# A change to a kernel

A Trainium2 kernel in raw Bass. Each change is traced through the code before it is run; then its result is given, and at the end why.

## The inputs

From the reference program:

~~~python
D_MODEL = 1024
BATCH = 1
SEQ = 1024
DEPTH = 1
CHUNK = 64
LEFT_CHUNKS = 8
BAND = (LEFT_CHUNKS + 1) * CHUNK
ATT_HEADS = 8
ATT_HEAD_DIM = 64
ATT_WIDTH = ATT_HEADS * ATT_HEAD_DIM
MAX_REL_DIST = 128
SGU_CHUNK = 128
SGU_GROUPS = 4
SGU_WIDTH = 512
SGU_GROUP_DIM = SGU_WIDTH // SGU_GROUPS
N_BRANCHES = 2
IN_WIDTH = 3 * ATT_WIDTH + 2 * SGU_WIDTH + N_BRANCHES * D_MODEL
D_FF = -(-(8 * D_MODEL) // (3 * 256)) * 256
EPS = 1e-6
_first_inputs = first_inputs
_narrow_inputs = first_inputs
D_PLE = 256
M_HEADS = 4
M_HEAD_DIM = 128
M_WIDTH = M_HEADS * M_HEAD_DIM
M_CONV = 5
M_CHUNK = 64
N_GATE = 4 * M_HEADS
A_HEADS = 8
A_KV_HEADS = 2
A_HEAD_DIM = 64
A_WIDTH = A_HEADS * A_HEAD_DIM
A_KV_WIDTH = A_KV_HEADS * A_HEAD_DIM
A_GROUP = A_HEADS // A_KV_HEADS
WINDOW = 128
A_BLOCK = 128
MIX_WIDTH = M_WIDTH + A_WIDTH
IN_WIDTH_2 = 4 * M_WIDTH + N_GATE + A_WIDTH + 2 * A_KV_WIDTH
D_FF_2 = ((-(-8 * D_MODEL // 3) + 255) // 256) * 256
ALPHA = (2 * DEPTH) ** 0.25
KW = 16
def setup_inputs(seed=0):
    out = dict(first_inputs(seed))
    for name, value in second_inputs(seed + 1).items():
        if name != "x":
            out[name + "_2"] = value
    for name, value in third_inputs(seed + 2).items():
        if name != "x":
            out[name + "_3"] = value
    return out
def setup_inputs(seed=0):
    import zlib
    import numpy as np
    out = dict(_drawn_inputs(seed))
    spreads = {}
    factors = {'conv_b_2': 35.832}
    for name, (base, spread) in spreads.items():
        noise = np.random.default_rng([zlib.crc32(name.encode()), seed]).standard_normal(out[name].shape)
        drawn = base * np.exp(spread * noise) if base else spread * noise
        out[name] = __import__('jax').numpy.asarray(drawn.astype(out[name].dtype))
    for name, factor in factors.items():
        out[name] = (out[name] * factor).astype(out[name].dtype)
    return out
~~~

## The kernel

This version passes the check below. Parts that the changes do not touch are left out, as marked.

~~~python
from contextlib import ExitStack, contextmanager
import numpy as np
import concourse.bass as bass
from concourse import mybir
F32 = mybir.dt.float32
F32R = mybir.dt.float32r
ALU = mybir.AluOpType
ACT = mybir.ActivationFunctionType
P = 128
TOK = 1024
HALF = 512
D = 1024
KT = D // P
TT = TOK // P
# ... lines 15 to 21 left out
class Turns:
    def __init__(self, engine):
        self.engine, self.base, self.per, self.reg, self.start = engine, {}, {}, None, {}
        self.turn = self.block = 0
    def count(self, name):
        n = self.base.get(name, 0)
        return n if self.reg is None or not self.per.get(name) else self.reg * self.per[name] + n
    def next(self, name):
        self.base[name] = self.base.get(name, 0) + 1
        return self.count(name)
# ... lines 32 to 34 left out
    def loop(self, times, **per):
        first, turn, block = dict(self.base), self.turn, self.block
# ... lines 37 to 45 left out
class Chain:
    def __init__(self, engine, sem):
        self.engine, self.sem, self.n, self.waited = engine, sem, 0, 0
    def link(self, instruction):
        instruction.then_inc(self.sem, 1)
        self.n += 1
        return instruction
    def sync(self):
        if self.n > self.waited:
            self.engine.wait_ge(self.sem, self.n)
            self.waited = self.n
    def reset(self):
        self.sync()
        if self.n:
            self.engine.sem_clear(self.sem)
        self.n = self.waited = 0
PARAMS = [("norm_mix", 8), ("b_gate", 16), ("norm_ffn", 8), ("norm_final", 8),
          ("heads", 52), ("gate_b", 1), ("sink", 8),
          ("ln1_g", 8), ("ln1_b", 8), ("ln2_g", 8), ("ln2_b", 8),
          ("ln3_g", 8), ("glu", 136), ("b_z", 4), ("cln_g", 4), ("cln_b", 4),
          ("pw_b", 4), ("gn_conv", 4), ("pairs", 20), ("final_g", 8),
          ("eps6", 1), ("eps5", 1)]
# ... lines 68 to 75 left out
HEAD_PAR = 2 * (TAPS + 1) + 1
FFN_TILES = 22
FFN_PAIRS = FFN_TILES // 2
# ... lines 79 to 84 stand in the diff
REACH = CONV_TAPS // 2
GLU_PAR = CONV_TAPS + 3
TAPS_BY_GLU = 12
# ... lines 88 to 91 left out
def keys_1(p):
    first = max(0, p - 4)
    return first * P, (p + 1 - first) * P, ATT_BIAS_1 - (p + 1 - first) * P
def keys_2(p):
    first, last = max(0, p - 1), min(TT - 1, p + 1)
    return first * P, (last + 1 - first) * P, (first - p + 1) * P
# ... lines 98 to 101 left out
def mixer_program(nc, x_t, blocks, n_blocks, params, consts, bias_1, bias_2, bias_3, sgu_rows, sgu_w, p_t,
                  out_t):
    with ExitStack() as ctx:
        def at(name, kib, shape, dtype=F32):
            return nc.alloc_sbuf_tensor_at(name, shape, dtype, offset=RESERVED + int(kib * 1024))
        ctx.enter_context(nc.sbuf_tensor("arena", [P, 52 * 1024 - 256], F32))
        raw = at("raw", 0, [P, 2, 1024])
        w_hi = at("w_hi", 8, [P, 2, 8, P], F32R)
        w_lo = at("w_lo", 16, [P, 2, 8, P], F32R)
# ... lines 111 to 115 left out
        ident = at("ident", 202.125, [P, P])
        mean_w = at("mean_w", 202.625, [P, P])
# ... lines 118 to 166 left out
        before = at("before", 193.75, [64, TT])
# ... lines 168 to 180 left out
        local = attention_buffers("local_", 120, 151, 182.25, 3 * P)
        local.q_t = at("local_queries", 124, [P, TOK])
        local.k_t = conv_in[:, 1, 4:TOK + 4]
# ... lines 184 to 192 stand in the diff
            q_t=at("near_q_t", 140.625, [P, TOK]), k_t=at("near_k_t", 144.625, [P, TOK]),
            v_tok=at("near_v_tok", 148.625, [P, TT, P]), v_t=at("near_v_t", 156.625, [P, TOK]),
            scores=at("near_scores", 164.625, [P, 2, 2, 384]), probs=at("near_probs", 152.625, [P, 2, 2, 384]),
# ... lines 196 to 201 left out
        q_bias = at("q_bias", 203.6875, [P, HEAD_PAIRS])
# ... lines 203 to 206 left out
        z_conv = [at(f"z_conv{j}", kib, [P, TOK])[:, :] for j, kib in enumerate((140.625, 144.625, 148.625, 188.625))]
        conv_rstd = at("conv_rstd", 160.625, [P, TOK])
        conv_square = at("conv_square", 164.625, [P, 2, TOK])
        c_hi = [at(f"c_hi{j}", kib, [P, TOK], F32R)[:, :] for j, kib in enumerate((164.625, 168.625, 156.625, 192.625))]
# ... lines 211 to 217 left out
        acc_all = ctx.enter_context(nc.psum_tensor("acc", [P, 4 * TOK], F32))
        acc = [acc_all[:, s * TOK:(s + 1) * TOK] for s in range(2)]
        turned = [acc_all[:, 2 * TOK + b * HALF:2 * TOK + (b + 1) * HALF] for b in range(3)]
        att_out = acc_all[:, 2 * TOK + 3 * HALF:4 * TOK]
        def sem(name):
            return ctx.enter_context(nc.semaphore(name))
        raw_in = [sem("raw_in0"), sem("raw_in1")]
        hi_split, w_split, w_used = sem("hi_split"), sem("w_split"), sem("w_used")
        acc_full = [sem("acc_full0"), sem("acc_full1")]
        acc_free = [sem("acc_free0"), sem("acc_free1")]
        x_in = [sem(f"x_in{k}") for k in range(KT)]
        const_in, x_back, bias_in, sgu_in = sem("const_in"), sem("x_back"), sem("bias_in"), sem("sgu_in")
        mask_in, p_in, group_in, stored = sem("mask_in"), sem("p_in"), sem("group_in"), sem("stored")
        rows_ready, hi_ready, lo_ready = sem("rows_ready"), sem("hi_ready"), sem("lo_ready")
        squared, square_used = sem("squared"), sem("square_used")
        sum_ready, centred = sem("sum_ready"), sem("centred")
        exp_done, p_ready, first_scored = sem("exp_done"), sem("p_ready"), sem("first_scored")
        turned_full, turned_copied, pv_done = sem("turned_full"), sem("turned_copied"), sem("pv_done")
        zero_ready, sgu_w_ready = sem("zero_ready"), sem("sgu_w_ready")
        var_ready, std_ready, ln_ready = sem("var_ready"), sem("std_ready"), sem("ln_ready")
        rows_done, soft_ready, cols_ready = sem("rows_done"), sem("soft_ready"), sem("cols_ready")
        ends_in, cols_made, cols_exp, chunk_full = sem("ends_in"), sem("cols_made"), sem("cols_exp"), sem("chunk_full")
        k_made, v_made, past_full, past_made = sem("k_made"), sem("v_made"), sem("past_full"), sem("past_made")
        q_exp = sem("q_exp")
        head_ready, r_out, r_in = sem("head_ready"), sem("r_out"), sem("r_in")
        conv_summed, conv_ready = sem("conv_summed"), sem("conv_ready")
# ... lines 244 to 249 stand in the diff
            return par[:, COL[name] + k:COL[name] + k + 1]
        block = ctx.enter_context(nc.Block())
        def claim(e, t):
            s = t.turn % 2
            if t.some(f"acc{s}"):
                e.wait_ge(acc_free[s], t.count(f"acc{s}"))
            return s
        def await_acc(e, t):
            s = t.turn % 2
            e.wait_ge(acc_full[s], t.next(f"acc{s}"))
            t.turn += 1
            return s
        def pass_acc(t, turns=1):
            for _ in range(turns):
                t.next(f"acc{t.turn % 2}")
                t.turn += 1
# ... lines 266 to 268 left out
        def take_block(pe, t):
            pe.wait_ge(w_split, t.next("block"))
            t.block += 1
            return (t.block - 1) % 2
# ... lines 273 to 275 left out
        def product(pe, t, pieces, fresh, parts_from=None):
            s = claim(pe, t)
            last = len(pieces) - 1
            for n, (slot, tile, hi, lo) in enumerate(pieces):
                if parts_from is not None:
                    pe.wait_ge(lo_ready, parts_from + n + 1)
                for m, (w, part) in enumerate(((w_hi, hi), (w_hi, lo), (w_lo, hi))):
                    for half in range(2):
                        c = slice(half * HALF, (half + 1) * HALF)
                        ins = pe.matmul(acc[s][:, c], w[:, slot, tile, :], part[:, c],
                                        start=(n == 0 and m == 0), stop=(n == last and m == 2))
                        if fresh and n == 0 and m == 0 and half == 0:
                            ins.then_inc(w_used, 1)
            ins.then_inc(acc_full[s], 1)
            t.next(f"acc{s}")
            t.turn += 1
        def feature_block(pe, t, parts_from=None):
            slot = take_block(pe, t)
            product(pe, t, [(slot, k, x_hi[:, k, :], x_lo[:, k, :]) for k in range(KT)], True, parts_from)
        def block_part(pe, t, slot, s, first, after):
            for k in range(first, after):
                for m, (w, part) in enumerate(((w_hi, x_hi), (w_hi, x_lo), (w_lo, x_hi))):
                    for half in range(2):
# ... lines 299 to 301 left out
                        if k == 0 and m == 0 and half == 0:
                            ins.then_inc(w_used, 1)
            if after == KT:
                ins.then_inc(acc_full[s], 1)
        def feature_pair(pe, t, parts_from):
# ... lines 307 to 311 left out
            def tile_of(b, k):
                for m, (w, part) in enumerate(((w_hi, x_hi), (w_hi, x_lo), (w_lo, x_hi))):
                    for half in range(2):
                        c = slice(half * HALF, (half + 1) * HALF)
                        ins = pe.matmul(acc[accs[b]][:, c], w[:, slots[b], k, :], part[:, k, c],
                                        start=(k == 0 and m == 0), stop=(k == KT - 1 and m == 2))
                        if (b, k, m, half) in ((0, 0, 0, 0), (1, KT - 1 - PAIR_LAG, 0, 0)):
                            ins.then_inc(w_used, 1)
# ... lines 320 to 330 left out
        def skip_block(pe, t):
            slot, s = take_block(pe, t), claim(pe, t)
            pe.matmul(acc[s][:, 0:P], w_hi[:, slot, 0, :], x_hi[:, 0, 0:P], start=True, stop=True).then_inc(w_used, 1)
        def turn_tiles(pe, t, source):
            s = claim(pe, t)
            for i in range(TT):
# ... lines 337 to 348 stand in the diff
                pe.wait_ge(squared, t.next("squared"))
                for half in range(2):
                    c = slice(half * HALF, (half + 1) * HALF)
                    ins = pe.matmul(acc[s][:, c], mean_w[:, :], square[:, k % 2, c],
# ... lines 353 to 358 left out
        def split_hi(act, t, source, hi):
            act.activation(hi, source, ACT.Copy).then_inc(hi_ready, 1)
            t.next("hi_ready")
        def split_lo(dve, t, source, hi, lo):
            dve.wait_ge(hi_ready, t.next("hi_ready"))
            dve.tensor_tensor(lo, source, hi.bitcast(F32), ALU.subtract).then_inc(lo_ready, 1)
            t.next("lo_ready")
        def mean_of_sum(pe, t):
            pe.wait_ge(sum_ready, t.next("sum_ready"))
            s = claim(pe, t)
            for half in range(2):
                c = slice(half * HALF, (half + 1) * HALF)
                ins = pe.matmul(acc[s][:, c], mean_w[:, :], rstd[:, c], start=True, stop=True)
            ins.then_inc(acc_full[s], 1)
            take_turn(pe, t)
# ... lines 374 to 389 stand in the diff
                    t.next("squared")
        def inverse_root(act, ch, out, source, eps, scale=1.0):
            ch.link(act.activation(out, source, ACT.Ln, bias=col(eps), scale=scale))
# ... lines 393 to 398 left out
        def square_to_sum(act, t, k):
            if k == 2 or k >= 4:
                t.next("square_used")
            if k >= 2:
                act.wait_ge(square_used, t.count("square_used"))
            act.activation(square[:, k % 2, :], h[:, k, :], ACT.Square).then_inc(squared, 1)
# ... lines 405 to 413 stand in the diff
                    else:
# ... lines 415 to 420 stand in the diff
                    act.wait_ge(hi_ready, t.count("hi_ready"))
                first = not rows and not t.some("acc0")
                for k in range(KT):
                    if first:
                        act.wait_ge(x_in[k], 16)
                    if rows:
                        s = t.turn % 2
                        pass_acc(t)
                        act.wait_ge(acc_free[s], t.count(f"acc{s}"))
# ... lines 430 to 435 stand in the diff
                if mode == "out":
                    act.dma_start(out_t[k * P:(k + 1) * P, :], out_rows[:, k, :]).then_inc(stored, 16)
                    continue
                if mode == "hold":
                    squares(act, t, k, row, col(beta, k))
                    if k % 2 == 0:
                        act.activation(h[:, k, :], row, ACT.Identity, bias=col(beta, k)).then_inc(hi_ready, 1)
# ... lines 443 to 446 left out
                if beta is not None:
                    ch.link(act.activation(row, row, ACT.Identity, bias=col(beta, k)))
                    ch.sync()
                if mode == "keep":
                    ch.link(act.activation(h[:, k, :], row, ACT.Copy, scale=ALPHA))
                split_hi(act, t, row, x_hi[:, k, :])
                t.next("lo_ready")
            if mode in ("split", "keep"):
                act.wait_ge(lo_ready, t.count("lo_ready"))
        def sum_tiles(dve, t, ch, centre, rows):
            for k in range(KT + 1):
                if rows and k < KT:
                    s = await_acc(dve, t)
# ... lines 460 to 463 left out
                if not centre:
# ... lines 465 to 467 left out
                if centre and rows:
                    done = t.turn - 1 if k == KT else t.turn - 2
                    dve.wait_ge(acc_free[done % 2], t.count(f"acc{done % 2}"))
                if j > 1:
                    ch.sync()
                    if not centre:
                        dve.wait_ge(square_used, t.count("square_used"))
                new = h[:, j, :] if centre else square[:, j % 2, :]
                old = rstd[:, :] if j > 1 else h[:, 0, :] if centre else square[:, 0, :]
# ... lines 477 to 479 left out
                elif centre:
                    ch.link(ins)
# ... lines 482 to 488 stand in the diff
                s = await_acc(dve, t)
                for k in range(KT):
                    t.next("squared")
                    if k < KT - 1:
                        t.next("square_used")
                    ins = dve.tensor_tensor(h[:, k, :], h[:, k, :], acc[s], ALU.subtract)
# ... lines 495 to 500 stand in the diff
                    if k >= 2 and k % 2 == 0 and mode == "hold":
                        dve.wait_ge(hi_ready, t.next("hi_ready"))
                    if k >= 3 and k % 2 and mode == "hold":
                        ch.sync()
                    if k >= 2 and mode in ("split", "keep"):
                        dve.wait_ge(lo_ready, t.count("lo_ready"))
                    row = out_rows[:, k, :] if mode == "out" else normed[:, k % 2, :]
                    dve.scalar_tensor_tensor(out=row, in0=h[:, k, :], scalar=col(gain, k), in1=rstd[:, :],
                                             op0=ALU.mult, op1=ALU.mult).then_inc(rows_ready, 1)
                if k >= 1 and mode == "hold":
                    made = t.next("squared")
                    if k < KT:
                        t.next("square_used")
# ... lines 514 to 519 stand in the diff
                dve.wait_ge(hi_ready, t.next("hi_ready"))
                ch.sync()
        def expect_parts(t, n):
# ... lines 523 to 526 left out
            return before
        def await_parts(pe, t, n):
            for _ in range(n):
# ... lines 530 to 536 stand in the diff
            def score(p):
                first, count, _ = keys(p)
                if joint:
                    s = claim(pe, t)
                    take_turn(pe, t)
                    for side in range(2):
                        ins = pe.matmul(acc[s][:, side * HALF:side * HALF + count],
                                        a.q_t[rows_of(side), p * P:(p + 1) * P],
                                        a.k_t[rows_of(side), first:first + count], start=True, stop=True)
# ... lines 546 to 548 left out
                for _ in range(2):
                    slots.append(claim(pe, t))
                    take_turn(pe, t)
                for c0 in range(0, count, 512):
                    c1 = min(count, c0 + 512)
                    for side in range(2):
                        ins = pe.matmul(acc[slots[side]][:, c0:c1], a.q_t[rows_of(side), p * P:(p + 1) * P],
                                        a.k_t[rows_of(side), first + c0:first + c1], start=True, stop=True)
                        if c1 == count:
                            ins.then_inc(acc_full[slots[side]], 1)
            def turn_probs(p):
                count = keys(p)[1]
# ... lines 561 to 571 left out
                if count > HALF:
# ... lines 573 to 575 left out
            def weigh_values(p):
                first, count, _ = keys(p)
                tiles = -(-count // P)
                if p == TT - 1:
                    for _ in range(3 if count > HALF else 2):
                        pe.wait_ge(turned_copied, t.next("turned_copied"))
                for c in range(tiles):
                    w = min(P, count - c * P)
                    for side in range(2):
                        ins = pe.matmul(att_out[rows_of(side), p % 4 * P:(p % 4 + 1) * P],
                                        a.v_tok[0:w, first // P + c, rows_of(side)],
# ... lines 587 to 591 left out
            for n in range(TT + 2):
                if n + ahead < TT:
                    score(n + ahead)
                if n == TT and next_block:
# ... lines 596 to 601 stand in the diff
                    if n == TT + 1 and next_block:
                        block_part(pe, t, slot, s, 3, 4)
                    weigh_values(n - 2)
            if next_block:
                block_part(pe, t, slot, s, 4, KT)
        def joint_vector(dve, t, ch, a, keys, limits, sink):
            def take_scores(p):
                _, count, bias_at = keys(p)
                own, s = 8 * (p % 2), await_acc(dve, t)
                for side in range(2):
                    ins = dve.tensor_tensor_reduce(
                        out=a.scores[:, p % 2, side, sink:sink + count],
                        in0=acc[s][:, side * HALF:side * HALF + count],
# ... lines 615 to 618 left out
            def norm_probs(p):
                count, own = keys(p)[1], 8 * (p % 2)
# ... lines 621 to 633 left out
        def att_vector(dve, t, ch, a, keys):
            def take_scores(p):
                _, count, bias_at = keys(p)
                slots = [await_acc(dve, t) for _ in range(2)]
# ... lines 638 to 660 left out
        def att_scalar(act, t, ch, a, keys, joint=False, sink=0, bias=None, by_columns=False):
# ... lines 662 to 717 left out
        def add_row(dve, t, j):
            s = await_acc(dve, t)
            dve.tensor_tensor(h[:, j, :], h[:, j, :], acc[s], ALU.add).then_inc(acc_free[s], 1)
        def add_rows(dve, t, ch):
            for j in range(KT):
                add_row(dve, t, j)
# ... lines 724 to 727 left out
        def qkv_scalar(act, t, a):
            for dst, scale in ((a.v_t[:, :], 1.0), (a.q_t[:, :], 0.125),
                               (a.v_tok[:, :, :].rearrange("p a b -> p (a b)"), 1.0), (a.k_t[:, :], 1.0)):
                s = await_acc(act, t)
                act.activation(dst, acc[s], ACT.Copy, scale=scale).then_inc(acc_free[s], 1)
# ... lines 733 to 764 left out
        def sgu_tensor(pe, t):
# ... lines 766 to 787 left out
            await_parts(pe, t, SGU_TILES)
# ... lines 789 to 793 left out
        def take_gate(act, t, branch):
            s = await_acc(act, t)
            act.activation(gate[:, branch, :], acc[s], ACT.Sigmoid, bias=small[:, 56 + branch:57 + branch])\
               .then_inc(acc_free[s], 1)
        def sgu_scalar(act, t, ch):
            act.wait_ge(lo_ready, t.count("lo_ready"))
            act.dma_start(sgu_par[:, :, :], sgu_rows.rearrange("r n -> (r n)").partition_broadcast(P)).then_inc(sgu_in, 16)
            for pair in range(2):
                for q in range(2):
                    s = await_acc(act, t)
                    act.activation(vs_t[:, q, :], acc[s], ACT.Gelu_apprx_tanh).then_inc(acc_free[s], 1)
                for j in (2 * pair, 2 * pair + 1):
                    s = await_acc(act, t)
# ... lines 807 to 811 left out
            for j in range(SGU_TILES):
                s = await_acc(act, t)
# ... lines 814 to 826 left out
        def sgu_vector(dve, t, ch):
# ... lines 828 to 849 left out
            for g in range(SGU_TILES):
                if g == 2:
                    pass_acc(t)
                s = await_acc(dve, t)
# ... lines 854 to 866 left out
        def merge_branches_tensor(pe, t):
            slot = take_block(pe, t)
            product(pe, t, [(slot, k, att_hi[:, k, :], att_lo[:, k, :]) for k in range(4)], True)
            product(pe, t, [(slot, 4 + k, sgu_hi[:, k, :], sgu_lo[:, k, :]) for k in range(4)], False)
        def merge_rows_tensor(pe, t):
            await_parts(pe, t, 1)
# ... lines 873 to 898 left out
        def merge_branches_vector(dve, t, ch):
            for branch in range(2):
                s = await_acc(dve, t)
# ... lines 902 to 913 left out
        def ffn_tensor(pe, t):
# ... lines 915 to 917 left out
            with t.loop(FFN_PAIRS - 1, acc0=6, acc1=6, block=6, hi_ready=2, lo_ready=2):
                feature_block(pe, t)
                await_parts(pe, t, 2)
# ... lines 921 to 924 left out
            await_parts(pe, t, 2)
            row_block(pe, t, [(hid_hi[:, k, :], hid_lo[:, k, :]) for k in range(2)])
        def hidden_scalar(act, t, rows):
            for k in range(2):
                s = await_acc(act, t)
# ... lines 930 to 943 left out
        def hidden_vector(dve, t, ch, rows):
            for k in range(2):
# ... lines 946 to 951 left out
                s = await_acc(dve, t)
# ... lines 953 to 973 left out
        def conv_input(act, t, part):
            s = await_acc(act, t)
            act.activation(conv_in[:, part, 4:TOK + 4], acc[s], ACT.Copy).then_inc(acc_free[s], 1)
        def take_value(act, t):
            s = await_acc(act, t)
            act.activation(vm_t[:, :], acc[s], ACT.Copy).then_inc(acc_free[s], 1)
        def gates_scalar(act, t, ch):
            act.dma_start(masks[:, :, :], consts[:, 2 * P:4 * P].rearrange("p (a b) -> p a b", b=P)).then_inc(mask_in, 16)
            s = await_acc(act, t)
# ... lines 983 to 995 left out
            s = await_acc(act, t)
# ... lines 997 to 1088 left out
        def mix_rows(pe, t):
            await_parts(pe, t, 1)
# ... lines 1091 to 1097 left out
        def head_tensor(pe, t, head):
# ... lines 1099 to 1155 left out
            slot, s = take_block(pe, t), claim(pe, t)
            take_turn(pe, t)
            parts = (0, 0, 2, 4, KT) if head else (0, 4, 6, 7, KT)
# ... lines 1159 to 1168 left out
        def head_scalar(act, t, ch, head):
            def conv_silu(head, part):
                if part == 0:
                    act.wait_ge(head_ready, head + 1)
                act.wait_ge(conv_summed, 2 * head + part + 1)
# ... lines 1174 to 1176 left out
            def output_gate():
                s = await_acc(act, t)
# ... lines 1179 to 1183 left out
            def take_values():
                act.wait_ge(chunk_full, 2 * head + 2)
                act.activation(v_one[:, :, 0:P], NUM[0].rearrange("p (a b) -> p a b", b=P), ACT.Copy).then_inc(v_made, 1)
# ... lines 1187 to 1232 left out
        def head_vector(dve, t, ch, head, taken):
# ... lines 1234 to 1251 left out
            for way in range(2):
                rows = chunks(w_own[:, way, :])
# ... lines 1254 to 1256 left out
            for way in range(2):
                rows = chunks(w_own[:, way, :])
# ... lines 1259 to 1281 left out
            s = await_acc(dve, t)
# ... lines 1283 to 1347 left out
        def window_tensor(pe, t):
            turn_tiles(pe, t, conv_in[:, 0, 4:TOK + 4])
            feature_block(pe, t)
            mix_rows(pe, t)
            for n in range(HEAD_PAIRS):
                if n:
                    await_parts(pe, t, 1)
# ... lines 1355 to 1364 stand in the diff
        def window_scalar(act, t, ch):
            split_mix(act, t)
            s = await_acc(act, t)
            act.activation(local.v_tok[:, :, :].rearrange("p a b -> p (a b)"), acc[s], ACT.Copy).then_inc(acc_free[s], 1)
            for n in range(HEAD_PAIRS):
# ... lines 1370 to 1378 stand in the diff
            ch.link(dve.tensor_scalar(small[:, 40:48], par[:, COL["sink"]:COL["sink"] + 8], -1.0, None, ALU.mult))
            ch.sync()
# ... lines 1381 to 1387 stand in the diff
                ch.sync()
                joint_vector(dve, t, ch, local, keys_2, [small[:, 40 + 2 * n + side:41 + 2 * n + side] for side in range(2)],
# ... lines 1390 to 1411 stand in the diff
                    if not first:
                        act.wait_ge(ple_used, t.next("ple_used"))
                    s = await_acc(act, t)
                    act.activation(ple_gate[:, q, :], acc[s], ACT.Sigmoid).then_inc(acc_free[s], 1)
            gates(True)
# ... lines 1417 to 1427 stand in the diff
                pass_acc(t)
                dve.wait_ge(acc_free[s], t.count(f"acc{s}"))
                ch.link(dve.tensor_tensor(ple_gate[:, n % 2, :], ple_gate[:, n % 2, :], ple[:, n, :], ALU.mult))
# ... lines 1431 to 1440 left out
        STAT = [acc_all[:, 2 * TOK:3 * TOK], acc_all[:, 3 * TOK:4 * TOK]]
# ... lines 1442 to 1446 left out
        def glu_scalar(act, t, ch):
            act.dma_start(group_w[:, :], consts[:, 4 * P:5 * P]).then_inc(group_in, 16)
            for j in range(CONV_TILES):
                if j >= 2:
                    act.wait_ge(acc_free[(t.turn + 1) % 2], t.count(f"acc{(t.turn + 1) % 2}"))
                s = await_acc(act, t)
# ... lines 1453 to 1470 left out
        def glu_vector(dve, t, ch):
# ... lines 1472 to 1475 left out
            for j in range(CONV_TILES):
# ... lines 1477 to 1479 left out
                s = await_acc(dve, t)
# ... lines 1481 to 1496 left out
        def near_rows(pe, t):
            await_parts(pe, t, 1)
# ... lines 1499 to 1512 left out
        def conv_tensor(pe, t):
# ... lines 1514 to 1522 left out
            slot, s = take_block(pe, t), claim(pe, t)
# ... lines 1524 to 1538 left out
            await_parts(pe, t, CONV_TILES)
            for b in range(CONV_TILES // 2):
                slot = take_block(pe, t)
# ... lines 1542 to 1548 left out
            await_parts(pe, t, CONV_TILES)
            row_block(pe, t, [(g_hi[:, k, :], g_lo[:, k, :]) for k in range(CONV_TILES)])
        def near_scalar(act, t, ch):
            def take(dst, func, scale=1.0, bias=0.0):
                s = await_acc(act, t)
                act.activation(dst, acc[s], func, scale=scale, bias=bias).then_inc(acc_free[s], 1)
            def take_by_columns(dst, func, scale=1.0, bias=0.0):
                s = await_acc(act, t)
# ... lines 1557 to 1587 left out
        def conv_scalar(act, t, ch):
            def take_z(j):
                s = await_acc(act, t)
                act.activation(z_conv[j], acc[s], ACT.Silu, bias=col("b_z", j)).then_inc(acc_free[s], 1)
            def take_y(g):
                s = await_acc(act, t)
# ... lines 1594 to 1596 left out
            def take_log(use, bank, out, eps="eps6", scale=1.0):
                act.wait_ge(stat_full, use + 1)
                act.activation(out, STAT[bank], ACT.Ln, bias=col(eps), scale=scale).then_inc(stat_free, 1)
# ... lines 1600 to 1669 left out
        def conv_vector(dve, t, ch):
# ... lines 1671 to 1695 left out
            def part(g):
# ... lines 1697 to 1713 left out
        def _(sp):
            sp.dma_start(raw[:, 0, :], blocks[0]).then_inc(raw_in[0], 16)
            sp.dma_start(raw[:, 1, :], blocks[1]).then_inc(raw_in[1], 16)
            with sp.Fori(1, n_blocks // 2) as i:
                for slot in range(2):
                    sp.wait_ge(w_split, 2 * i - 1 + slot)
                    sp.dma_start(raw[:, slot, :], blocks[bass.ds(2 * i + slot, 1)].rearrange("a p n -> p (a n)"))\
                      .then_inc(raw_in[slot], 16)
        @block.gpsimd
        def _(pool):
# ... lines 1724 to 1729 left out
            def split_block(slot):
                whole = raw[:, slot, :]
                hi = w_hi[:, slot, :, :].rearrange("p a b -> p (a b)")
                pool.tensor_tensor(hi, whole, nothing, ALU.add).then_inc(hi_split, 1)
                return whole, hi, w_lo[:, slot, :, :].rearrange("p a b -> p (a b)")
            for b in range(2):
                pool.wait_ge(raw_in[b], 16)
                whole, hi, lo = split_block(b)
                pool.wait_ge(hi_split, b + 1)
                pool.tensor_tensor(lo, whole, hi.bitcast(F32), ALU.subtract).then_inc(w_split, 1)
            with pool.Fori(1, n_blocks // 2) as i:
                for slot in range(2):
                    pool.wait_ge(w_used, 2 * i + slot)
                    pool.wait_ge(raw_in[slot], 16 * i + 16)
                    whole, hi, lo = split_block(slot)
                    pool.wait_ge(hi_split, 2 * i + slot + 1)
                    pool.tensor_tensor(lo, whole, hi.bitcast(F32), ALU.subtract).then_inc(w_split, 1)
        @block.tensor
        def _(pe):
# ... lines 1749 to 1751 left out
            norm_tensor(pe, t, (34, 30))
            att1_tensor(pe, t)
            sgu_tensor(pe, t)
            merge_tensor(pe, t)
            norm_tensor(pe, t, (20, 30))
            ffn_tensor(pe, t)
# ... lines 1758 to 1765 stand in the diff
            norm_tensor(pe, t, (26, 30), held=True)
            glu_tensor(pe, t)
            near_tensor(pe, t)
            conv_tensor(pe, t)
            norm_tensor(pe, t, (14, 0))
        @block.scalar
        def _(act):
            t, ch = Turns(act), Chain(act, s_chain)
            act.dma_start(par[:, :], params).then_inc(const_in, 16)
            act.dma_start(ident[:, :], consts[:, 0:P]).then_inc(const_in, 16)
            act.dma_start(mean_w[:, :], consts[:, P:2 * P]).then_inc(const_in, 16)
# ... lines 1777 to 1780 left out
            norm_scalar(act, t, ch, "split")
# ... lines 1782 to 1784 left out
            norm_scalar(act, t, ch, "split", rows=True)
            ffn_scalar(act, t, ch)
            norm_scalar(act, t, ch, "keep", rows=True)
# ... lines 1788 to 1794 stand in the diff
            norm_scalar(act, t, ch, "hold", centre=True, eps="eps5", beta="ln2_b")
            norm_scalar(act, t, ch, "split", summed=True)
            glu_scalar(act, t, ch)
            near_scalar(act, t, ch)
            conv_scalar(act, t, ch)
            norm_scalar(act, t, ch, "out", rows=True)
            act.wait_ge(stored, 16 * KT)
        @block.vector
        def _(dve):
            t, ch = Turns(dve), Chain(dve, v_chain)
            dve.wait_ge(const_in, 48)
            norm_vector(dve, t, ch, "split", "norm_mix")
# ... lines 1807 to 1809 left out
            norm_vector(dve, t, ch, "split", "norm_ffn", rows=True)
            ffn_vector(dve, t, ch)
            norm_vector(dve, t, ch, "keep", "norm_final", rows=True)
# ... lines 1813 to 1819 stand in the diff
            norm_vector(dve, t, ch, "hold", "ln2_g", centre=True, summed=True, beta="ln2_b")
            norm_vector(dve, t, ch, "split", "ln3_g", summed=True)
            glu_vector(dve, t, ch)
            near_vector(dve, t, ch)
            conv_vector(dve, t, ch)
            norm_vector(dve, t, ch, "out", "final_g", rows=True)
# ... lines 1826 to 1829 left out
def row_blocks(w, k, n=1):
    parts = w[k * P:(k + n) * P].reshape(n, P, KT, P).transpose(1, 2, 0, 3)
    return [parts[:, g * (KT // n):(g + 1) * (KT // n)].reshape(P, KT, P) for g in range(n)]
def ffn_blocks(w_in, w_out):
    hidden = w_in.shape[1] // 2 // P
    for i in range(hidden // 2 + 1):
        columns = [c for k in (2 * i, 2 * i + 1) if k < hidden for c in (k, hidden + k)]
        rows = row_blocks(w_out, 2 * i - 2, 2) if i else []
        yield from [column_block(w_in, c) for c in columns[:1]] + rows + [column_block(w_in, c) for c in columns[1:]]
def first_blocks(w_in, w_br_att, w_br_sgu, w_out, w_ffn_in, w_ffn_out):
    for hp in range(HEAD_PAIRS):
        for group in (2, 0, 1):
            yield column_block(w_in, 4 * group + hp)
# ... lines 1843 to 1845 left out
    for n in range(KT + 1):
        if n < KT:
            yield column_block(w_in, 20 + n)
            yield column_block(w_in, 28 + n)
        if n:
            yield from row_blocks(w_out, n - 1)
        if n < KT:
            both = np.concatenate([w_br_att, w_br_sgu])[:, n * P:(n + 1) * P]
            yield both.reshape(KT, P, P).transpose(1, 0, 2)
    yield from ffn_blocks(w_ffn_in, w_ffn_out)
# ... lines 1856 to 1860 left out
def second_blocks(w_in, w_out, w_ffn_in, w_ffn_out, w_ple_gate, w_ple_proj):
    gates, a_q, a_k = 2048, 2064, 2576
    yield column_block(spread_gates(w_in[:, gates:a_q]), 0)
    yield column_block(w_in, 0)
    yield column_block(w_in, 4)
    for head in range(M_HEADS):
        yield column_block(w_in, 8 + head)
        if head:
            yield from row_blocks(w_out, head - 1)
        following = [column_block(w_in, head + 1), column_block(w_in, 4 + head + 1)] if head < M_HEADS - 1 \
            else [column_block(w_in[:, a_k:], 1), column_block(w_in[:, a_k:], 0)]
        out_gate = column_block(w_in, 12 + head)
# ... lines 1873 to 1887 stand in the diff
    for j in range(CONV_TILES):
        yield column_block(w_in, 4 + j)
        yield column_block(w_in, j)
    yield column_block(w_in, 20)
    for pair in range(HEAD_PAIRS):
        for group in (12, 16, 24):
            yield column_block(w_in, group + pair)
        if pair:
            yield from row_blocks(w_out, 4 + pair - 1)
        yield column_block(w_in, 21 + pair if pair < HEAD_PAIRS - 1 else 8)
    for j in range(1, CONV_TILES):
        yield column_block(w_in, 8 + j)
    for b in range(2):
        yield pw_w[:, 2 * b * P:(2 * b + 2) * P].reshape(4, P, 2, P).transpose(1, 2, 0, 3).reshape(P, KT, P)
    yield from row_blocks(w_out, 4 + HEAD_PAIRS - 1)
    yield from row_blocks(w_out, 0, 4)
def near_bias(rpb):
    table = np.full((HEADS, P, N_BIAS_3), NEG, np.float32)
    for p in (0, 1, TT - 1):
        first, count, at = BIAS_3[p]
        q, k = p * P + np.arange(P)[:, None], first + np.arange(count)[None, :]
# ... lines 1909 to 1992 left out
~~~

## The check

Each version is built for the chip and then run in the instruction-level simulator with its race detector on. The run must end, and the outputs must be finite and agree with the reference within bounds. A version can fail by a data race, a semaphore race, a deadlock, NaN or inf, wrong values, a read of memory that it has not written, or a refusal by the build. The simulator fills memory that was never written with NaN and refuses most reads of bytes that still belong to an earlier tile. The race detector takes semaphore waits and drains, with what follows from them, as order. Queue order serves between TensorE's matmuls and transposes, except in the row-tile case below; on another engine it does not order a compute instruction's write after an earlier compute instruction's read, whatever the distance. It also counts as data races, when nothing orders them, two engines on one PSUM bank and 32-partition quadrant, reads included; two matmuls from different row tiles of one tiling mode into one bank and quadrant; and two Pool instructions in which different Q7 cores both read or both write the same 16 partitions, the cores being counted from each operand's start partition. A wait on an engine's compute instruction covers its earlier compute instructions. Most reads of SBUF or PSUM bytes last written under another tensor's name are refused, padding included.

## Change 1, to the kernel above

~~~diff
--- before.py
+++ after.py
@@ -79,6 +79,7 @@
 ATT_BIAS_1 = 640
 HEADS = 8
 HEAD_PAIRS = HEADS // 2
+PLE_PARTS = 2 * KT
 SGU_TILES = 4
 CONV_TILES = 4
 CONV_TAPS = 31
@@ -184,9 +185,9 @@
         local.scores = at("window_scores", 190, [P, 2, 2, 392])
         att2_hi = at("att2_hi", 161, [P, TOK], F32R)
         att2_lo = at("att2_lo", 165, [P, TOK], F32R)
-        p_rows = at("p_rows", 120, [P, 2, TOK])
-        p_hi = at("p_hi", 176, [P, 2, TOK], F32R)
-        p_lo = at("p_lo", 184, [P, 2, TOK], F32R)
+        p_hi = at("p_hi", 72, [P, 2, TOK], F32R)
+        p_rows = at("p_rows", 80, [P, 2, TOK])
+        p_lo = at("p_lo", 80, [P, 2, TOK], F32R)
         ple = at("ple", 144, [P, KT, TOK])
         ple_gate = at("ple_gate", 120, [P, 2, TOK])
         near = Buffers(
@@ -244,6 +245,7 @@
         args_ready, w_exp = sem("args_ready"), sem("w_exp")
         num_full, num_free, h_ready = sem("num_full"), sem("num_free"), sem("h_ready")
         ple_used, conv_done = sem("ple_used"), sem("conv_done")
+        ple_full, ple_taken, ple_moved = sem("ple_full"), sem("ple_taken"), sem("ple_moved")
         stat_full, stat_free = sem("stat_full"), sem("stat_free")
         v_chain, s_chain = sem("v_chain"), sem("s_chain")
         def col(name, k=0):
@@ -337,12 +339,13 @@
                 ins = pe.transpose(acc[s][:, i * P:(i + 1) * P], source[:, i * P:(i + 1) * P], ident[:, :])
             ins.then_inc(acc_full[s], 1)
             take_turn(pe, t)
-        def row_block(pe, t, operands):
+        def row_block(pe, t, operands, release=True):
             n = len(operands)
             for _ in range(n):
                 slot = take_block(pe, t)
                 for j in range(KT // n):
-                    product(pe, t, [(slot, j * n + k, hi, lo) for k, (hi, lo) in enumerate(operands)], j == 0)
+                    product(pe, t, [(slot, j * n + k, hi, lo) for k, (hi, lo) in enumerate(operands)],
+                            release and j == 0)
         def sum_squares(pe, t, tiles=KT, weights=None):
             s = claim(pe, t)
             for k in range(tiles):
@@ -374,16 +377,64 @@
         def keep_clock(pe, n):
             for _ in range(n):
                 pe.matmul(acc_all[:, 2 * TOK:2 * TOK + P], mean_w[:, :], ident[:, :], start=True, stop=True)
-        def norm_tensor(pe, t, idle, centre=False, held=False):
+        def release_blocks(pe, n):
+            pe.matmul(acc_all[:, 2 * TOK:2 * TOK + P], mean_w[:, :], ident[:, :], start=True, stop=True).then_inc(w_used, n)
+        ple_banks = [acc_all[:, (4 + b) * HALF:(5 + b) * HALF] for b in (2, 0, 1, 3)]
+        def ple_parts(pe, slot, first, after):
+            for i in range(first, after):
+                if 4 <= i < 12:
+                    pe.wait_ge(ple_taken, i - 3)
+                elif 12 <= i < 15:
+                    pe.wait_ge(ple_moved, i - 11)
+                elif i == 15:
+                    pe.wait_ge(ple_taken, 9)
+                c = slice(i % 2 * HALF, (i % 2 + 1) * HALF)
+                for k in range(2):
+                    for m, (w, part) in enumerate(((w_hi, p_hi), (w_hi, p_lo), (w_lo, p_hi))):
+                        ins = pe.matmul(ple_banks[i % 4], w[:, slot, i // 2 % 4 * 2 + k, :], part[:, k, c],
+                                        start=(k == 0 and m == 0), stop=(k == 1 and m == 2))
+                ins.then_inc(ple_full, 1)
+        def ple_beside_norm(pe, t, slot):
+            def parts(stage):
+                if stage == 0:
+                    ple_parts(pe, slot, 3, 6)
+                elif stage == 1:
+                    ple_parts(pe, slot, 6, 8)
+                    release_blocks(pe, 2)
+                else:
+                    ple_parts(pe, take_block(pe, t), 8, 16)
+            return parts
+        def take_ple(act, first, after):
+            for i in range(first, after):
+                act.wait_ge(ple_full, i + 1)
+                act.activation(ple[:, i // 2, i % 2 * HALF:(i % 2 + 1) * HALF], ple_banks[i % 4], ACT.Copy)\
+                   .then_inc(ple_taken, 1)
+        def take_ple_beside_norm(act):
+            def parts(stage):
+                first, after = ((3, 6), (6, 8), (11, 12))[stage]
+                take_ple(act, first, after)
+            return parts
+        def move_ple(dve):
+            for i in range(8, 11):
+                dve.wait_ge(ple_full, i + 1)
+                dve.tensor_copy(ple[:, i // 2, i % 2 * HALF:(i % 2 + 1) * HALF], ple_banks[i % 4])\
+                   .then_inc(ple_moved, 1)
+        def norm_tensor(pe, t, idle, centre=False, held=False, beside=None):
+            if beside is not None:
+                beside(0)
             keep_clock(pe, idle[0])
             if held:
                 sum_squares(pe, t)
                 keep_clock(pe, idle[1])
                 return
             mean_of_sum(pe, t)
+            if beside is not None:
+                beside(1)
             keep_clock(pe, idle[1])
             if centre:
                 sum_squares(pe, t)
+                if beside is not None:
+                    beside(2)
                 keep_clock(pe, idle[2])
             else:
                 for _ in range(KT):
@@ -405,9 +456,11 @@
             if k == KT - 1:
                 t.next("square_used")
         def norm_scalar(act, t, ch, mode, centre=False, rows=False, eps="eps6", beta=None,
-                        summed=False):
+                        summed=False, beside=None):
             if centre:
                 pass_acc(t, KT + 1 if rows else 1)
+                if beside is not None:
+                    beside(0)
                 for k in range(KT):
                     if k < KT - 1:
                         act.wait_ge(centred, t.next("centred"))
@@ -415,6 +468,8 @@
                         act.wait_ge(acc_free[(t.turn - 1) % 2], t.count(f"acc{(t.turn - 1) % 2}"))
                     squares(act, t, k, h[:, k, :])
                 t.next("square_used")
+                if beside is not None:
+                    beside(1)
             elif not summed:
                 if not rows and t.some("acc0"):
                     await_all_taken(act, t)
@@ -430,6 +485,8 @@
                     square_to_sum(act, t, k)
             s = await_acc(act, t)
             inverse_root(act, ch, rstd[:, :], acc[s], eps).then_inc(acc_free[s], 1)
+            if beside is not None:
+                beside(2)
             for k in range(KT):
                 row = normed[:, k % 2, :]
                 act.wait_ge(rows_ready, t.next("rows_ready"))
@@ -482,7 +539,7 @@
                 else:
                     ins.then_inc(square_used, 1)
                     t.next("square_used")
-        def norm_vector(dve, t, ch, mode, gain, centre=False, rows=False, summed=False, beta=None):
+        def norm_vector(dve, t, ch, mode, gain, centre=False, rows=False, summed=False, beta=None, beside=None):
             if not summed:
                 sum_tiles(dve, t, ch, centre, rows)
             if centre:
@@ -495,6 +552,8 @@
                     ins.then_inc(centred if k < KT - 1 else acc_free[s], 1)
             s = t.turn % 2
             pass_acc(t)
+            if beside is not None:
+                beside()
             dve.wait_ge(acc_free[s], t.count(f"acc{s}"))
             for k in range(KT + 1):
                 if k < KT:
@@ -514,6 +573,8 @@
                     if k % 2 == 0:
                         dve.wait_ge(squared, made)
                         ch.link(dve.tensor_scalar(h[:, k - 1, :], normed[:, 1, :], col(beta, k - 1), None, ALU.add))
+                if beside is not None and k - 1 == KT // 2:
+                    dve.wait_ge(ple_full, PLE_PARTS)
                 if k >= 1 and mode in ("split", "keep"):
                     split_lo(dve, t, normed[:, (k - 1) % 2, :], x_hi[:, k - 1, :], x_lo[:, k - 1, :])
             if mode == "hold":
@@ -530,7 +591,7 @@
                 t.next("hi_ready")
                 t.next("lo_ready")
             pe.wait_ge(lo_ready, t.count("lo_ready"))
-        def att_tensor(pe, t, a, keys, next_block=True, joint=False, sink=0):
+        def att_tensor(pe, t, a, keys, next_block=True, joint=False, sink=0, beside=None):
             ahead = 1 if joint else 0
             def rows_of(side):
                 return slice(64 * side, 64 * side + 64)
@@ -596,6 +657,8 @@
                     slot, s = take_block(pe, t), claim(pe, t)
                     take_turn(pe, t)
                     block_part(pe, t, slot, s, 0, 3)
+                if n == TT and beside is not None:
+                    beside()
                 if 1 <= n <= TT:
                     turn_probs(n - 1)
                 if n >= 2:
@@ -1355,10 +1418,17 @@
                     row_block(pe, t, [(att2_hi[:, :], att2_lo[:, :])])
                 else:
                     await_all_taken(pe, t)
-                att_tensor(pe, t, local, keys_2, next_block=n < HEAD_PAIRS - 1, joint=True, sink=1)
-            keep_clock(pe, 12)
+                if n < HEAD_PAIRS - 1:
+                    att_tensor(pe, t, local, keys_2, joint=True, sink=1)
+            release_blocks(pe, 1)
+            await_parts(pe, t, 2)
+            slot = take_block(pe, t)
+            att_tensor(pe, t, local, keys_2, next_block=False, joint=True, sink=1,
+                       beside=lambda: ple_parts(pe, slot, 0, 1))
+            ple_parts(pe, slot, 1, 3)
             await_parts(pe, t, 1)
-            row_block(pe, t, [(att2_hi[:, :], att2_lo[:, :])])
+            row_block(pe, t, [(att2_hi[:, :], att2_lo[:, :])], release=False)
+            return slot
         def take_total(act, t, ch, a, hi):
             split_hi(act, t, a.total[:, :], hi)
             t.next("lo_ready")
@@ -1370,9 +1440,17 @@
                 act.dma_start(local.bias[:, :, 0:3 * P], bias_2[n]).then_inc(bias_in, 16)
                 s = await_acc(act, t)
                 act.activation(local.q_t[:, :], acc[s], ACT.Copy, scale=0.125).then_inc(acc_free[s], 1)
+                if n == HEAD_PAIRS - 1:
+                    act.dma_start(p_rows[:, :, :], p_t.rearrange("(k p) n -> p k n", p=P)).then_inc(p_in, 16)
+                    act.wait_ge(p_in, 16)
+                    for k in range(2):
+                        split_hi(act, t, p_rows[:, k, :], p_hi[:, k, :])
+                        t.next("lo_ready")
                 pass_acc(t, KT)
                 att_scalar(act, t, ch, local, keys_2, joint=True, sink=1)
                 take_total(act, t, ch, local, att2_hi[:, :])
+            act.wait_ge(lo_ready, t.count("lo_ready"))
+            take_ple(act, 0, 3)
         def window_vector(dve, t, ch):
             pass_acc(t, 2)
             add_rows(dve, t, ch)
@@ -1381,7 +1459,11 @@
             for n in range(HEAD_PAIRS):
                 if n:
                     pass_acc(t)
-                    add_rows(dve, t, ch)
+                    for j in range(KT):
+                        add_row(dve, t, j)
+                        if n == HEAD_PAIRS - 1 and j == 3:
+                            for k in range(2):
+                                split_lo(dve, t, p_rows[:, k, :], p_hi[:, k, :], p_lo[:, k, :])
                 dve.wait_ge(bias_in, t.next("bias_in") * 16)
                 ch.link(dve.tensor_copy(local.scores[:, :, :, 0],
                                         small[:, 40 + 2 * n:42 + 2 * n].unsqueeze(1).to_broadcast([P, 2, 2])))
@@ -1390,22 +1472,10 @@
                              1)
                 split_lo(dve, t, local.total[:, :], att2_hi[:, :], att2_lo[:, :])
         def ple_tensor(pe, t):
-            keep_clock(pe, 14)
-            await_parts(pe, t, 2)
-            row_block(pe, t, [(p_hi[:, k, :], p_lo[:, k, :]) for k in range(2)])
             with t.loop(KT // 2, acc0=1, acc1=1, block=2):
                 feature_block(pe, t)
                 feature_block(pe, t)
         def ple_scalar(act, t, ch):
-            act.wait_ge(lo_ready, t.count("lo_ready"))
-            act.dma_start(p_rows[:, :, :], p_t.rearrange("(k p) n -> p k n", p=P)).then_inc(p_in, 16)
-            act.wait_ge(p_in, 16)
-            for k in range(2):
-                split_hi(act, t, p_rows[:, k, :], p_hi[:, k, :])
-                t.next("lo_ready")
-            for n in range(KT):
-                s = await_acc(act, t)
-                act.activation(ple[:, n, :], acc[s], ACT.Copy).then_inc(acc_free[s], 1)
             act.wait_ge(lo_ready, t.count("lo_ready"))
             def gates(first):
                 for q in range(2):
@@ -1417,11 +1487,8 @@
             with t.loop(KT // 2 - 1, acc0=1, acc1=1, ple_used=2):
                 gates(False)
         def ple_vector(dve, t, ch):
-            for k in range(2):
-                split_lo(dve, t, p_rows[:, k, :], p_hi[:, k, :], p_lo[:, k, :])
-            pass_acc(t, KT)
-            for s in range(2):
-                dve.wait_ge(acc_free[s], t.count(f"acc{s}"))
+            dve.wait_ge(ple_taken, PLE_PARTS - 3)
+            dve.wait_ge(ple_moved, 3)
             ch.reset()
             for n in range(KT):
                 s = t.turn % 2
@@ -1758,8 +1825,8 @@
             norm_tensor(pe, t, (16, 34))
             gates_tensor(pe, t)
             mlstm_tensor(pe, t)
-            window_tensor(pe, t)
-            norm_tensor(pe, t, (20, 9, 38), centre=True)
+            slot = window_tensor(pe, t)
+            norm_tensor(pe, t, (2, 0, 0), centre=True, beside=ple_beside_norm(pe, t, slot))
             ffn_tensor(pe, t)
             ple_tensor(pe, t)
             norm_tensor(pe, t, (20, 9, 0), centre=True)
@@ -1788,7 +1855,9 @@
             gates_scalar(act, t, ch)
             mlstm_scalar(act, t, ch)
             window_scalar(act, t, ch)
-            norm_scalar(act, t, ch, "keep", centre=True, rows=True, eps="eps5", beta="ln1_b")
+            norm_scalar(act, t, ch, "keep", centre=True, rows=True, eps="eps5", beta="ln1_b",
+                        beside=take_ple_beside_norm(act))
+            take_ple(act, 12, 16)
             ffn_scalar(act, t, ch)
             pass_acc(t, KT)
             ple_scalar(act, t, ch)
@@ -1813,7 +1882,7 @@
             gates_vector(dve, t, ch)
             mlstm_vector(dve, t, ch)
             window_vector(dve, t, ch)
-            norm_vector(dve, t, ch, "keep", "ln1_g", centre=True, rows=True)
+            norm_vector(dve, t, ch, "keep", "ln1_g", centre=True, rows=True, beside=lambda: move_ple(dve))
             ffn_vector(dve, t, ch)
             add_rows(dve, t, ch)
             ple_vector(dve, t, ch)
@@ -1873,15 +1942,18 @@
         yield from (following[0], out_gate, following[1]) if head else (out_gate, *following)
     q_heads = w_in[:, a_q:a_k].reshape(D, 2, 4, 64)
     out_heads = w_out[512:].reshape(2, 4, 64, D)
+    ple_blocks = row_blocks(w_ple_proj, 0, 2)
     for n in range(HEAD_PAIRS + 1):
         if n < HEAD_PAIRS:
             yield column_block(q_heads[:, :, n].reshape(D, P), 0)
         if n == 0:
             yield from row_blocks(w_out, M_HEADS - 1)
+        if n == HEAD_PAIRS:
+            yield ple_blocks[0]
         if n:
             yield from row_blocks(out_heads[:, n - 1].reshape(P, D), 0)
+    yield ple_blocks[1]
     yield from ffn_blocks(w_ffn_in, w_ffn_out)
-    yield from row_blocks(w_ple_proj, 0, 2)
     for n in range(KT):
         yield column_block(w_ple_gate, n)
 def third_blocks(w_in, pw_w, w_out):
~~~

### Trace

1. Diff hunks, in order.
- PLE_PARTS = 16.
- p_hi moves to 72 KiB. p_rows and p_lo both move to 80 KiB.
- Three new semaphores: ple_full, ple_taken, ple_moved.
- row_block gains release, which can suppress its w_used increment.
- release_blocks adds a dummy matmul that increments w_used by n.
- ple_banks, ple_parts, take_ple and move_ple compute the projection in 16 half-tiles in the upper PSUM half. ple_beside_norm splits them around the norm.
- norm_tensor, norm_scalar and norm_vector gain beside hooks. norm_vector also waits for ple_full at k-1 == 4.
- att_tensor gains beside at n == TT.
- window_tensor, window_scalar and window_vector load and split p in the last head pair, and start parts 0 to 2.
- ple_tensor, ple_scalar and ple_vector lose the old projection. ple_vector waits for 13 taken and 3 moved.
- The main programs pass the hooks, with idle counts (2, 0, 0).
- The host order puts ple_blocks[0] before the last row block and ple_blocks[1] after it.

2. SBUF names. Act's split_hi reads p_rows[k] after `act.wait_ge(p_in, 16)`. DVE then writes p_lo[k] over the same 4 KiB with equal element addresses, after the hi_ready wait. Does p_lo[0] damage p_rows[1]? No: tile 0 is 80 to 84 KiB and tile 1 is 84 to 88. Later readers use p_hi and p_lo by name. Other owners of 72 to 88 KiB stand in omitted lines, so that part stays undecided.

3. Weight slots. Pool reloads block b once w_used reaches b, that is, once block b-1 has started. Before the last attention `release_blocks(pe, 1)` stands in for the start of the first projection block. That admits the row block into the other slot, whose previous matmuls precede it on PE. The row block runs with release=False, so the projection slot stays intact through part 7. `release_blocks(pe, 2)` then supplies the row block's count and the second projection block's. The first matches parts 0 to 7 being finished. The second frees the row slot, also finished. Host order agrees: projection, row, projection, FFN.

4. Counts. Act takes 0-2, 3-5, 6-7, 11 and 12-15: 3+3+2+1+4 = 13 = PLE_PARTS - 3. DVE moves 8, 9 and 10. Part 4 waits for taken 1 and part 11 for taken 8. Part 12 waits for moved 1 (part 8), part 14 for moved 3 (part 10), and part 15 for taken 9 (part 11). Each same-bank predecessor of a projection part is covered.

5. Can it hang? Act takes part 11 after the Ln, before its row loop. DVE moves 8 to 10 before its acc_free wait. PE issues 8 to 15 after sum_squares. Parts 12 to 15 need only those takes, so DVE's `dve.wait_ge(ple_full, PLE_PARTS)` is reachable. Nothing printed forms a cycle.

6. Banks. `ple_banks = [... for b in (2, 0, 1, 3)]` starts at columns (4+b)*512:
- i%4 = 0: bank 6
- i%4 = 1: bank 4, columns 2048 to 2559
- i%4 = 2: bank 5
- i%4 = 3: bank 7

7. Start of the sequence. Part 0 goes to bank 6 at n == TT of the last attention. turned has banks 4, 5 and 6, and weigh_values waits for three copies only if count > HALF. Here count is at most 384, so two are counted. The body of turn_probs is partly omitted, so the use of bank 6 is not fully visible. Parts 1 and 2 (banks 4 and 5) follow weigh_values(7), which waited for turned_copied twice. Part 3 (bank 7, att_out) follows the await_parts for the attention total.

8. Which other instructions write these banks? keep_clock writes `acc_all[:, 2 * TOK:2 * TOK + P]`, columns 2048 to 2175: bank 4, the bank of parts 1, 5, 9 and 13. release_blocks writes the same columns. The call inside window_tensor comes before part 0 and after the preceding attention's copies were awaited, so it is clean.

9. norm_tensor with beside: `beside(0)` runs ple_parts(3, 6).
- Part 3 has no wait.
- Part 4 waits for ple_taken 1.
- Part 5 waits for ple_taken 2, which frees part 1's bank, and writes all 512 columns of bank 4. Its last matmul raises ple_full to 6.

The next PE instructions are `keep_clock(pe, idle[0])` with idle[0] = 2: two matmuls with start=True into columns 0 to 127 of bank 4. No wait lies between.

10. Does anything make Act read part 5 first? Act's take_ple(3, 6) waits for ple_full >= 6, then copies all of bank 4 and raises ple_taken to 6. PE would need ple_taken >= 6 before the dummy matmuls, but the highest value it has waited for is 2. The read and the two writes are therefore unordered on one bank and all quadrants. PE queue order covers only the matmuls among themselves. The Trainium skill's PSUM page says a TensorE write beside a ScalarE read of one bank and quadrant raises a collision, and that the hardware neither arbitrates nor stalls.

11. Values suffer too. start=True overwrites, so 128 columns of part 5 (ple tile 2, tokens 512 to 639) become mean_w times the identity if the dummies land before the copy. They immediately follow the matmul that Act waits for, so this is likely.

12. The second dummy. After mean_of_sum, stage 1 runs parts 6 and 7, which wait for ple_taken 3 and 4, then `release_blocks(pe, 2)` writes bank 4. sum_ready comes from DVE, and so do the acc_free increments that claim waits for here; DVE has not waited for Act's copy of part 5, so neither proves it. This is another unordered pair. Part 9 in bank 4 meets no later dummy before its move. Part 13 is taken before the FFN by Act, and the printed part of ffn_tensor shows no dummy.

13. Weighing. Slots, counts and termination close on printed lines. The dummy matmuls into bank 4 right after part 5 are unordered with Act's copy on every schedule, since no wait exists in that direction. Corrupted ple values follow from the same fault but are met later, at the comparison. The forecast is a data race in PSUM bank 4 between PE's keep_clock and Act's take_ple of part 5.

Verdict before the run: it fails with a data race (chance of passing: 4 in 100).

### Result

The version failed with a data race.

~~~text
PsumBankConflict: PSUM bank conflict (core 0): Activation READ(acc) and the earlier PE WRITE(acc) both use PSUM bank 4, partitions 0-31, and nothing orders them: the earlier instruction is PE instruction #8812 and engine Activation is only synchronized with PE instructions through #8810.
Prior Instruction I-5523 :  PE Matmult out=[dt.float32@acc_set+2048:[[4096, 128], [1, 128]]] in=[dt.float32@ident_57_set:[[128, 128], [1, 128]], dt.float32@mean_w_58_set:[[128, 128], [1, 128]]] start_tensor_calc=True stop_tensor_calc=True tile_size=(128, 128) tile_position=(0, 0) 
Current Instruction I-10288 : ACT Activation wait:S[ple_full]>=6 out=[dt.float32@ple_138_set+2560:[[8192, 128], [1, 512]]] in=[dt.float32@acc_set+2048:[[4096, 128], [1, 512]], 0, 1, 0] func=ActivationFunctionType.Copy  update:S[ple_taken]++1
~~~

## Trying a fix

Steps 9 and 10 found it: Act's read of part 5 is I-10288, waiting for ple_full>=6; keep_clock's 128-column write to bank 4 is I-5523, PE #8812, beyond #8810. Step 12's release_blocks shares the gap. PE must await ple_taken 6; one wait in stage 0 serves both.

~~~diff
--- before.py
+++ after.py
@@ -399,4 +399,5 @@
                 if stage == 0:
                     ple_parts(pe, slot, 3, 6)
+                    pe.wait_ge(ple_taken, 6)
                 elif stage == 1:
                     ple_parts(pe, slot, 6, 8)
~~~

The sixth ple_taken increment is Act's copy of part 5, so the wait orders both idle matmuls and the later release_blocks after it. Act reaches that copy before its centred waits, so no cycle appears. No count changes. Part 9 is moved with no dummy after it. The remaining risk lies in omitted lines: a dummy matmul inside ffn_tensor beside part 13, or another owner of the SBUF ranges. Chance of passing: 77 in 100.

The patched version passed the check.

The pass confirms that one wait orders both places, `keep_clock` and `release_blocks(pe, 2)`, after Act's copy of part 5; neither was tested alone, and nothing ran on a chip. The patch cures the fault. It gives up overlap: parts 6 and 7 and `mean_of_sum` now also follow that copy. The wait need not stand in stage 0: with `idle[0]` = 0 the first two dummies are gone, and it could stand directly before `release_blocks(pe, 2)`. That form was not run.

## Why change 1 failed

The deciding rule, from the Trainium skill's PSUM page and the check, is that two engines on one bank and quadrant need an order, reads included. A chip can be harmed: that page gives `PSUM_COLLISION` and wrong reads where the two accesses meet in time, and `start=True` would overwrite 128 columns if it lands first (not run). The old kernel read its projection from `acc[s]`, in the lower banks, under `await_acc`.

The trace in hindsight. Steps 9 and 10 decided it, and both hold. Recounted: banks 6, 4, 5, 7; 13 takes plus 3 moves make 16; part 11 waits for 8 taken, part 15 for 9.

The second hazard, step 12's `release_blocks(pe, 2)`, is real in the printed code but was not the reported pair; in the patched version the same wait precedes it. Step 2 left other owners of 72 to 88 KiB open and step 7 part of `turn_probs`; step 12's FFN remark rests on a partly omitted body. The passing run settles these doubts for the simulator only.

To carry over. When a change puts live data into a PSUM bank at a time when the bank used to be idle, list each clock-keeping or semaphore-carrying dummy matmul that writes the bank, and check that a wait, direct or through another engine, orders each one against every access of the bank by another engine, and that none comes between the write of the live data and its last read.
